# A change to a kernel

A Trainium2 kernel in raw Bass. Each change is traced through the code before it is run; then its result is given, and at the end why.

## The inputs

From the reference program:

~~~python
D_MODEL = 1024
BATCH = 1
SEQ = 128
DEPTH = 2
DEC_BATCH = 1
DEC_SEQ = 256
PAST_LEN = 128
GRID_W = 64
EPS = 1e-6
NEG_BIG = -1e30
ATTN_QBLK = 128
A_HEADS = 4
A_DIM = 32
ROPE_BASE = 10000.0
B_HEADS = 4
B_DK = 64
B_DV = 64
B_CHUNK = 32
C_HEADS = 4
C_DIM = 64
NA_WIN_H = 8
NA_WIN_W = 16
NA_QW = 16
NA_KW = NA_QW + NA_WIN_W
D_GROUPS = 4
D_GROUP_DIM = 64
A_W = A_HEADS * 2 * A_DIM
B_KW = B_HEADS * B_DK
B_VW = B_HEADS * B_DV
C_W = C_HEADS * C_DIM
D_W = D_GROUPS * D_GROUP_DIM
MIX_W = A_W + B_VW + C_W + D_W
PROJ_SPLITS = (A_W, A_W, A_W, B_KW, B_KW, B_KW, B_VW, B_VW, C_W, C_W, C_W, D_W)
PROJ_W = 3 * A_W + 3 * B_KW + 2 * B_VW + 3 * C_W + D_W
N_EXPERTS = 16
N_GROUPS = 4
TOP_K = 2
D_EXPERT = 512
kernel_name = "hybrid_dit_prefix_step"
_drawn_inputs = setup_inputs
def setup_inputs(seed: int = 0) -> dict:
    key = jax.random.key(seed)
    ks = jax.random.split(key, 26)
    f32 = jnp.float32
    nrm = lambda k, shape, s: jax.random.normal(k, shape, f32) * s
    return {
        "x_prompt": nrm(ks[0], (BATCH, SEQ, D_MODEL), 1.0),
        "x_sample": nrm(ks[1], (DEC_BATCH, DEC_SEQ, D_MODEL), 1.0),
        "cache_diff_k": nrm(ks[2], (DEC_BATCH, DEPTH, A_HEADS, PAST_LEN, 2 * A_DIM), 1.0),
        "cache_diff_v": nrm(ks[3], (DEC_BATCH, DEPTH, A_HEADS, PAST_LEN, 2 * A_DIM), 1.0),
        "cache_na_k": nrm(ks[4], (DEC_BATCH, DEPTH, C_HEADS, PAST_LEN, C_DIM), 1.0),
        "cache_na_v": nrm(ks[5], (DEC_BATCH, DEPTH, C_HEADS, PAST_LEN, C_DIM), 1.0),
        "state_hgrn": nrm(ks[6], (DEC_BATCH, DEPTH, 2, B_HEADS, B_DK, B_DV), 0.5),
        "c": nrm(ks[7], (DEC_BATCH, D_MODEL), 1.0),
        "c_ctx": nrm(ks[8], (D_MODEL,), 1.0),
        "norm1_g": 1.0 + nrm(ks[9], (DEPTH, D_MODEL), 0.05),
        "norm2_g": 1.0 + nrm(ks[10], (DEPTH, D_MODEL), 0.05),
        "ada_w": nrm(ks[11], (DEPTH, D_MODEL, 6 * D_MODEL), 0.5 * D_MODEL ** -0.5),
        "ada_b": nrm(ks[12], (DEPTH, 6 * D_MODEL), 0.02),
        "w_in": nrm(ks[13], (DEPTH, D_MODEL, PROJ_W), D_MODEL ** -0.5),
        "w_out": nrm(ks[14], (DEPTH, MIX_W, D_MODEL), MIX_W ** -0.5),
        "diff_lambda": nrm(ks[15], (DEPTH, 4, A_DIM), 0.1),
        "diff_subln_g": 1.0 + nrm(ks[16], (DEPTH, 2 * A_DIM), 0.05),
        "hgrn_lb_logits": nrm(ks[17], (DEPTH, 2, B_KW), 0.5),
        "hgrn_norm_g": 1.0 + nrm(ks[18], (DEPTH, B_DV), 0.05),
        "na_rpb": nrm(ks[19], (DEPTH, C_HEADS, 2 * NA_WIN_H - 1, 2 * NA_WIN_W - 1), 0.5),
        "router_w": nrm(ks[20], (D_MODEL, N_EXPERTS), D_MODEL ** -0.5),
        "router_b": nrm(ks[21], (N_EXPERTS,), 0.01),
        "moe_w_gate": nrm(ks[22], (DEPTH, N_EXPERTS, D_MODEL, D_EXPERT), D_MODEL ** -0.5),
        "moe_w_up": nrm(ks[23], (DEPTH, N_EXPERTS, D_MODEL, D_EXPERT), D_MODEL ** -0.5),
        "moe_w_down": nrm(ks[24], (DEPTH, N_EXPERTS, D_EXPERT, D_MODEL), D_EXPERT ** -0.5),
        "final_norm_g": 1.0 + nrm(ks[25], (D_MODEL,), 0.05),
    }
def setup_inputs(seed=0):
    import zlib
    import numpy as np
    out = dict(_drawn_inputs(seed))
    spreads = {}
    factors = {'state_hgrn': 8.0, 'hgrn_norm_g': 4.049}
    for name, (base, spread) in spreads.items():
        noise = np.random.default_rng([zlib.crc32(name.encode()), seed]).standard_normal(out[name].shape)
        drawn = base * np.exp(spread * noise) if base else spread * noise
        out[name] = __import__('jax').numpy.asarray(drawn.astype(out[name].dtype))
    for name, factor in factors.items():
        out[name] = (out[name] * factor).astype(out[name].dtype)
    return out
~~~

## The kernel

This version passes the check below. Parts that the changes do not touch are left out, as marked.

~~~python
import math
from contextlib import ExitStack
import numpy as np
import concourse.bass as bass
from concourse import mybir
F32 = mybir.dt.float32
U32 = mybir.dt.uint32
ALU = mybir.AluOpType
ACT = mybir.ActivationFunctionType
AX = mybir.AxisListType.X
P = 128
D = 1024
KC = D // P
L = 2
NT = 3
T = NT * P
H = 4
HP = 2
GRID_W = 64
EPS = 1e-6
NE = 16
FE = 512
FC = FE // P
BANKS = 8
SLOTS = 4
# ... lines 26 to 29 left out
DCOLS = 2 * NLEV * P + 4 * P + 2
TINY = 2.0 ** -60
RPB_H, RPB_W = 15, 31
# ... lines 33 to 48 stand in the diff
UNITS = [(t, hp) for t in range(NT) for hp in range(HP)]
ATT = ([("A", 0, h) for h in range(H)] + [("C", 0, h) for h in range(H)]
       + [(m, t, h) for m in "AC" for t in (1, 2) for h in range(H)])
BSLOTS = 2 * len(UNITS)
NSLOT_PROJ = 8
LAST_A = max(i for i, (m, _, _) in enumerate(ATT) if m == "A")
NORM_B, NORM_A = 3, LAST_A + 5
AQ, AK, AV, BV, BG, CV, DU = 0, 256, 512, 768, 1024, 1280, 1536
PTOK = 1792
def filler_jobs(l, at):
# ... lines 59 to 61 left out
    b = BETWEEN[l]
    return ([("row", *b[n])] if n < len(b) else []) + ([("mod", *b[n - 1])] if n else [])
def filler(l, at):
    kind, i = at
    n = i - NSLOT_PROJ if kind == "B" else BSLOTS - NSLOT_PROJ + (i - 1) // 3
# ... lines 67 to 72 stand in the diff
        jobs += [("row", l, j)] + ([("mod", *blocks[n - 1])] if n else [])
    return jobs + [("mod", *blocks[-1])]
def b_jobs(l, n):
    u, h2 = n // 2, n % 2
    jobs = [("kd", l, u)] if h2 == 0 else []
    jobs += [("gram", l, u, h2, g) for g in range(4)] + ([("kv", l, u)] if h2 == 0 else [])
    return jobs + filler_jobs(l, ("B", n))
# ... lines 80 to 95 stand in the diff
        if i < len(ATT):
            jobs += [("sc", l, i, m) for m in range(2 if ATT[i][0] == "A" else 1)]
        if 0 <= i - 2 < len(ATT):
            jobs += [("pT", l, i - 2)]
        if i >= 3:
            jobs += [("ao", l, i - 3)]
# ... lines 102 to 110 stand in the diff
    for l in range(L):
        for job in layer_jobs(l):
# ... lines 113 to 120 left out
def hybrid_step(nc, x_prompt, x_sample, cache_diff_k, cache_diff_v, cache_na_k, cache_na_v, state_hgrn, ada_w, ada_b,
# ... lines 122 to 125 left out
    with ExitStack() as ctx:
# ... lines 127 to 131 left out
        x = sb("x", [P, NT, D])
        hT = sb("hT", [P, KC, T])
        gate = sb("gate", [P, 2, D])
        big = sb("big", [P, 7168])
        dbuf = sb("dbuf", [P, 2 * DCOLS])
        bbuf = sb("bbuf", [P, 3852])
        mprod = sb("mprod", [P, 8, P])
        attT = sb("attT", [P, len(UNITS) * 2, P])
# ... lines 140 to 158 left out
        rtmp = sb("rtmp", [P, 512])
        small = sb("small", [P, 320])
        ps = ctx.enter_context(nc.psum_tensor("ps", [P, BANKS, 512], F32))
        def carve(buf, at, *shape):
            names = "abcde"[:len(shape)]
            v = buf[:, at:at + int(np.prod(shape))]
            if len(shape) == 1:
                return v
            return v.rearrange(f"p ({' '.join(names)}) -> p {' '.join(names)}", **dict(zip(names, shape)))
        def strided(v, offset, *dims):
            return bass.AP(v.tensor, v.offset + offset, [list(v.ap[0])] + [list(d) for d in dims])
        tok = carve(big, 0, NT, PTOK)
        cqT = carve(big, NT * PTOK, HP, T)
        ckT = carve(big, NT * PTOK + HP * T, HP, 4 * P)
        xn = carve(big, 0, NT, D)
        htok = carve(big, 0, NT, D)
        ybuf = carve(big, NT * D, 2, D)
        sS = carve(big, NT * D + 2 * D, FE)
        zb = carve(big, NT * D + 2 * D + FE, FE)
        yr = carve(big, 0, NT, 2, D)
        junk = carve(big, 2 * NT * D, D)
        qT = carve(bbuf, 0, HP, T)
# ... lines 181 to 186 left out
        Z = carve(dbuf, 0, 2, HP, T)
        E = carve(dbuf, 2 * HP * T, 2, HP, T)
        F = carve(dbuf, 4 * HP * T, 2, HP, T)
        dec = [dbuf[:, u * DCOLS:(u + 1) * DCOLS] for u in range(2)]
        prob = carve(dbuf, 0, 2, 2, T)
        wmix = carve(dbuf, 4 * T, 2, T)
        scb = carve(dbuf, 6 * T, 2, T)
        wT = carve(dbuf, 8 * T, 2, T)
        oB = carve(dbuf, 10 * T, NT * H, 64)
        squares = carve(mprod[:, :, :].rearrange("p a b -> p (a b)"), 0, NT * H, 64)
        xg = carve(dbuf, 0, 2, D)
        hTg = carve(dbuf, 2 * D, KC, P)
# ... lines 199 to 204 stand in the diff
        nkout = carve(rtmp, 0, H, 64)
        stout = carve(rtmp, 256, HP, 2, 64)
        o = [0]
        def cst(*shape):
            v = carve(const, o[0], *shape)
            o[0] += int(np.prod(shape))
            return v
# ... lines 212 to 266 left out
        landed = [sem(f"slot{s}_landed") for s in range(SLOTS)]
        d_x, d_const, d_par, d_row, d_out = (sem(n) for n in ("x_landed", "consts_landed", "params_landed", "rows_landed", "outputs_stored"))
        d_st, d_y = sem("scan_states_stored"), sem("y_stored")
# ... lines 270 to 288 left out
        s_rope, s_bias, s_mx, s_pr, s_w = (sem(n) for n in ("rope_done", "bias_masked", "neg_max_ready", "c_latent_probs_ready", "weights_ready"))
# ... lines 290 to 292 left out
        def bank(job, i=0):
            b, nth = place[job]
            return b, nth + i
        def begin(pe, job, i=0):
# ... lines 297 to 300 left out
        def ready(eng, job, i=0):
            b, nth = bank(job, i)
            eng.wait_ge(full[b], nth)
            return ps[:, b, :]
        def moved(eng, job, i=0):
            b, nth = bank(job, i)
            eng.wait_ge(free[b], nth)
        def release(eng, ins, job, i=0):
            b, nth = bank(job, i)
            ins.then_inc(free[b], 1)
            eng.wait_ge(free[b], nth)
        last_job = {}
# ... lines 313 to 319 stand in the diff
        EXPERT_LAST = ["a", "u", "dn1"]
        def exponents(eng, step, l, u):
            t, hp = UNITS[u]
            c2, out = C2[:, hp, t, :], dec[u % 2]
            for n, m in enumerate(LEVELS):
                M, nb = 2 * m, P // (2 * m)
                ref = strided(c2, m, [129, 2], [M, nb], [0, m])
                right, left = (strided(c2, 1 + o_, [P, 2], [M, nb], [1, m]) for o_ in (m, 0))
                step(eng.tensor_tensor(strided(out, n * 2 * P + m, [P, 2], [M, nb], [1, m]), right, ref, ALU.subtract))
                step(eng.tensor_tensor(strided(out, n * 2 * P, [P, 2], [M, nb], [1, m]), ref, left, ALU.subtract))
            at = NLEV * 2 * P
            step(eng.tensor_copy(out[:, at:at + P], c2[:, 1:129]))
            step(eng.tensor_copy(out[:, at + 3 * P:at + 4 * P], c2[:, 129:257]))
            step(eng.tensor_scalar(out[:, at + P:at + 2 * P], c2[:, 129:257], -1.0, c2[:, 257:258], ALU.mult, ALU.add))
            step(eng.tensor_scalar(out[:, at + 2 * P:at + 3 * P], c2[:, 1:129], -1.0, c2[:, 128:129], ALU.mult, ALU.add))
            eng.tensor_copy(out[:, at + 4 * P:at + 4 * P + 2], strided(c2, 128, [129, 2])).then_inc(s_diff, 1)
            eng.wait_ge(s_diff, l * len(UNITS) + u + 1)
# ... lines 337 to 348 left out
        def _(sp):
            sp.dma_start(par[:, :], params).then_inc(d_par, 16)
            for l in range(L):
# ... lines 352 to 372 left out
                def expert_block(e, i, q, first):
                    slot = (len(PRE[l]) + q) % SLOTS
# ... lines 375 to 383 left out
                    sp.dma_start(dst, src).then_inc(landed[slot], 16)
# ... lines 385 to 393 left out
                with sp.If(n_ov > 0):
                    with sp.Fori(0, n_ov) as r:
                        e = sp.value_load(ovt[0:1, bass.ds(r + 1, 1)], min_val=0, max_val=NE - 1)
                        for q, view in enumerate((gview, uview, dview)):
                            dst = ring[:, q, :].rearrange("p (k n) -> p k n", k=(KC, KC, FC)[q])
# ... lines 399 to 407 left out
        def _(pool):
# ... lines 409 to 421 left out
            for l in range(L):
# ... lines 423 to 425 left out
                    pool.dma_start(cachek[:, n, :, :], src[0, l].rearrange("h p d -> p h d")).then_inc(d_cache, 16)
                for hp in range(HP):
# ... lines 428 to 435 stand in the diff
                    pool.wait_ge(d_st, 16 * HP * 2 * l)
                    pool.wait_ge(d_out, 16 * 4 * l)
                qk = tok[:, 1:3, 0:512]
                for t in range(2):
                    v = qk[:, t, :].rearrange("p (g r) -> p g r", r=32)
                    pr = qk[:, t, :].rearrange("p (g r two) -> p g r two", r=16, two=2)
                    rr = rtmp[:, :].rearrange("p (g r two) -> p g r two", r=16, two=2)
                    sn = ropes[:, t, :].unsqueeze(1).broadcast_to([P, 16, 16])
                    step(pool.tensor_tensor(rr[:, :, :, 0], pr[:, :, :, 1], sn, ALU.mult))
                    step(pool.tensor_tensor(rr[:, :, :, 1], pr[:, :, :, 0], sn, ALU.mult))
                    step(pool.tensor_tensor(v, v, ropec[:, t, :].unsqueeze(1).broadcast_to([P, 16, 32]), ALU.mult))
# ... lines 447 to 457 stand in the diff
                    for qt in range(2):
                        for r2 in range(2):
# ... lines 460 to 466 left out
                moved(pool, ("cvdu", l, 0))
                for dst, c0 in ((new_diff_k, AK), (new_diff_v, AV), (new_na_v, CV)):
                    pool.dma_start(dst[0, l].rearrange("h p d -> p h d"),
                                   tok[:, 0, c0:c0 + 256].rearrange("p (h d) -> p h d", h=H)).then_inc(d_out, 16)
# ... lines 471 to 474 left out
                for n in range(HP * 2):
                    hp, d = n // 2, n % 2
                    pool.dma_start(new_state[0, l, d, 2 * hp:2 * hp + 2].rearrange("h k v -> (h k) v"),
                                   stout[:, hp, d, :]).then_inc(d_st, 16)
                for n, o_ in enumerate((oB, oA)):
# ... lines 480 to 490 left out
                    ins = pool.tensor_tensor(o_, o_, gsub[:, 1 - n, l, :].unsqueeze(1).broadcast_to([P, 12, 64]), ALU.mult)
                    if n == 0:
                        step(ins)
                        ob = o_.rearrange("p (t h) c -> p t (h c)", t=NT)
                        ins = pool.tensor_tensor(ob, ob, tok[:, :, BG:BG + 256], ALU.mult)
# ... lines 496 to 523 left out
                with pool.If(n_ov > 0):
                    for b in range(2):
                        pool.wait_ge(d_sc[b], 16 * (NE // 2) * (l + 1))
                    with pool.Fori(0, n_ov) as r:
                        row = pool.value_load(ovt[0:1, bass.ds(r + (1 + MAXOV), 1)], min_val=0, max_val=(NE - 1) * T + 2 * CAP)
                        pool.dma_start(lsto[:, :], table[bass.ds(row, CAP)]).then_inc(o_["list_landed"], 16)
# ... lines 530 to 543 left out
            pool.dma_start(gate[:, 0, :], final_norm_g.partition_broadcast(P)).then_inc(d_fin, 16)
            pool.wait_ge(d_st, 16 * HP * 2 * L)
        @block.scalar
        def _(act):
# ... lines 548 to 568 left out
            def gate_copy(l, which):
                for s in range(2):
# ... lines 571 to 577 stand in the diff
            def modulate(l, which):
                act.wait_ge(s_mod, 2 * l + which + 1)
                for k in range(1, KC, 2):
                    job = ("hT", 2 * l + which, k)
                    p = ready(act, job)
                    for s, (a, b) in enumerate(((0, P), (P, T))):
                        ins = act.activation(hT[:, k, a:b], p[:, a:b], ACT.Identity, scale=A1[:, which, k, s:s + 1],
# ... lines 585 to 587 left out
                    release(act, ins, job)
            def copy_out(dst, job, cols=None, src=None):
                p = ready(act, job)
                release(act, act.activation(dst, p[:, 0:cols] if src is None else src(p), ACT.Copy), job)
# ... lines 592 to 595 left out
            for l in range(L):
                sum_squares(2 * l)
                if l == 0:
                    for n in range(len(ADA_FIRST)):
                        row_copy([(0, j) for j in ADA_FIRST], n)
                modulate(l, 0)
                if l == 0:
# ... lines 603 to 621 stand in the diff
                    act.wait_ge(s_diff, l * len(UNITS) + u + 1)
                    act.activation(dec[u % 2], dec[u % 2], ACT.Exp).then_inc(s_dec, 1)
                def fill_in(at):
                    n = filler(l, at)
                    if n is not None and n < len(BETWEEN[l]):
                        row_copy(BETWEEN[l], n)
                def keys_out(u):
                    copy_out(kdT[:, u % 2, 0:2 if UNITS[u][0] == 0 else 1, :].rearrange("p a b -> p (a b)"), ("kd", l, u),
# ... lines 630 to 655 stand in the diff
                    copy_out(Ud[:, c, 256:768], ("du", l, c, 1), 512)
                for c in range(2):
                    copy_out(hT[:, 6 + c, :], ("dy", l, c), T)
# ... lines 659 to 669 stand in the diff
                                 src=lambda p: p[:, 0:P].rearrange("p (a b) -> p a b", a=HP))
                for hp in range(HP):
                    copy_out(aqT[:, hp, :], ("aT", l, 0, hp), T)
                for hp in range(HP):
                    copy_out(akT[:, hp, :], ("aT", l, 1, hp), 4 * P)
                for i in range(len(ATT) + 3):
                    if i < len(ATT):
# ... lines 677 to 679 left out
                        if i >= 2:
                            ready(act, ("pT", l, i - 2))
# ... lines 682 to 684 left out
                        else:
                            scale = 32 ** -0.5 if m == "A" else 64 ** -0.5
                            for mp in range(2 if m == "A" else 1):
                                p = ready(act, ("sc", l, i, mp))
                                release(act, act.activation(prob[:, i % 2, mp, 0:nk], p[:, 0:nk], ACT.Exp, scale=scale,
                                                            bias=nmx[:, i % 2, mp:mp + 1],
                                                            accum_out=sums[:, i % 2, mp:mp + 1]), ("sc", l, i, mp))
                    if 0 <= i - 2 < len(ATT):
                        nk = T if ATT[i - 2][1] else P
                        copy_out(wT[:, i % 2, 0:nk], ("pT", l, i - 2), nk)
                    if i >= 3:
                        m, t, h = ATT[i - 3]
                        p = ready(act, ("ao", l, i - 3))
                        act.wait_ge(s_w, l * len(ATT) + i - 2)
                        dst = (oA if m == "A" else oC)[:, t * H + h, :]
                        release(act, act.activation(dst, p[:, 0:64], ACT.Copy, scale=rsum[:, (i - 3) % 4, 0:1]), ("ao", l, i - 3))
                    fill_in(("AC", i))
                    if i == NORM_B + 1:
                        rstd_guess(12, 24, s_pss, 2 * l + 1, s_pln)
                    if i == NORM_A + 1:
                        rstd_guess(0, 12, s_pss, 2 * l + 2, s_pln)
                for c in range(1, 6, 2):
                    copy_out(hT[:, c, :], ("mT", l, c), T)
                ready(act, ("mod", *BETWEEN[l][-1]))
# ... lines 709 to 716 stand in the diff
                    moved(act, ("hb", l, t, 0))
# ... lines 718 to 723 stand in the diff
                    release(act, act.activation(dst, p, ACT.Copy), job, e)
                def expert(i, es, first=False, last=False):
# ... lines 726 to 730 left out
                    if not last:
                        p = ready(act, ("a", l), e)
                        release(act, act.activation(sS, p, ACT.Silu), ("a", l), e)
                    if not first:
                        p = ready(act, ("dn0", l), e - 1)
                        stored(act, l, i, es - 1)
                        release(act, act.activation(ybuf[:, (es - 1) % 2, 0:512], p, ACT.Copy, scale=gate_of(e - 1)), ("dn0", l), e - 1)
# ... lines 738 to 746 left out
                with act.If(n_ov > 0):
                    with act.Fori(0, n_ov) as r:
                        act.wait_ge(o_["tensor"], 4 * r + 2)
                        act.activation(sS, ps[:, 2, :], ACT.Silu).then_inc(o_["scalar"], 1)
            sum_squares(2 * L)
        @block.vector
        def _(dve):
# ... lines 754 to 764 left out
            def normalize(n):
                dve.wait_ge(s_ss, n + 1)
                dve.tensor_scalar(ms[:, 0:NT], ss[:, 0:NT], 1.0 / D, EPS, ALU.mult, ALU.add).then_inc(s_ms, 1)
# ... lines 768 to 776 left out
            def modulation(l, j):
                p = ready(dve, ("mod", l, j))
                b = par_ab[:, l, 4 * j:4 * j + 4].unsqueeze(2).broadcast_to([P, 4, 2])
                release(dve, dve.tensor_tensor(modv[:, l, 4 * j:4 * j + 4, :], p[:, 0:8].rearrange("p (c s) -> p c s", s=2), b, ALU.add), ("mod", l, j))
# ... lines 781 to 806 left out
            def operands(l, u):
                t, hp = UNITS[u]
                d_, q0, k0 = dec[u % 2], qT[:, hp, t * P:(t + 1) * P], kT[:, 0, hp, t * P:(t + 1) * P]
                dve.wait_ge(s_dec, l * len(UNITS) + u + 1)
# ... lines 811 to 824 left out
                dve.wait_ge(s_X, l * len(UNITS) + u + 1)
            def masked_scores(l, u, h2):
                dst = attT[:, 2 * u + h2, :]
                for half in range(2):
                    for g in (2 * half, 2 * half + 1):
                        n = min(4, GRAM - 4 * g)
                        p = ready(dve, ("gram", l, u, h2, g))
                        release(dve, dve.tensor_tensor(mprod[:, 4 * (g % 2):4 * (g % 2) + n, :],
                                                       p[:, 0:n * P].rearrange("p (a b) -> p a b", a=n),
                                                       mk[:, 4 * g:4 * g + n, :], ALU.mult), ("gram", l, u, h2, g))
# ... lines 835 to 841 left out
                dve.wait_ge(s_att, (l * len(UNITS) + u) * 2 + h2 + 1)
            def states(l, u):
                t, hp = UNITS[u]
                job = ("kv", l, u)
                p = ready(dve, job)
                if t == 0:
                    dve.wait_ge(s_rope, l + 1)
                else:
                    dve.wait_ge(d_state, 16 * 4 * (l + 1))
                for h2 in range(2):
                    r = slice(64 * h2, 64 * h2 + 64)
                    if t == 0:
                        ins = dve.tensor_copy(stout[r, hp, :, :], p[r, 0:2 * P].rearrange("p (d c) -> p d c", d=2)[:, :, 64 * h2:64 * h2 + 64])
                    else:
                        ins = dve.scalar_tensor_tensor(out=S1[r, hp, t - 1, :], in0=S0[r, hp, t - 1, :],
# ... lines 857 to 860 left out
                release(dve, ins, job)
# ... lines 862 to 868 left out
            for l in range(L):
                normalize(2 * l)
                if l == 0:
                    for j in ADA_FIRST:
                        modulation(0, j)
# ... lines 874 to 914 left out
                def fill_in(at):
                    n = filler(l, at)
                    if n:
                        modulation(*BETWEEN[l][n - 1])
# ... lines 919 to 932 left out
                for i in range(len(ATT) + 3):
# ... lines 934 to 974 left out
                    fill_in(("AC", i))
# ... lines 976 to 985 left out
                for c in range(0, 6, 2):
                    p = ready(dve, ("mT", l, c))
                    release(dve, dve.tensor_copy(hT[:, c, :], p[:, 0:T]), ("mT", l, c))
                gate_diagonals(l, 0)
                for s in range(2):
                    for b in range(2):
                        moved(dve, ("gbc", l, 0, s, b))
                for t in range(NT):
                    for b in range(2):
                        job = ("wo", l, b, t)
                        p = ready(dve, job)
                        release(dve, dve.tensor_tensor(mflat[:, 0:512], p, gate[:, min(t, 1), b * 512:(b + 1) * 512], ALU.mult), job)
                        xs = x[:, t, b * 512:(b + 1) * 512]
                        ins = dve.tensor_tensor(xs, xs, mflat[:, 0:512], ALU.add)
# ... lines 1000 to 1003 left out
                gate_diagonals(l, 1)
# ... lines 1005 to 1014 stand in the diff
                dve.wait_ge(s_re, l + 1)
# ... lines 1016 to 1043 left out
                p = ready(dve, ("pos", l))
                step(dve.tensor_tensor(posn, p[:, 0:NT * NE].rearrange("p (t e) -> p t e", t=NT),
                                       erow.unsqueeze(1).broadcast_to([P, NT, NE]), ALU.add))
                release(dve, dve.tensor_copy(cnt, p[:, NT * NE:(NT + 1) * NE]), ("pos", l))
                payf = pay[:, :, :, :].bitcast(F32)
                tmp3 = slotc.rearrange("p (t g) e -> p t (g e)", g=4)
                for k in range(2):
                    step(dve.tensor_tensor(tmp3, picks[k], posn, ALU.mult))
                    step(dve.tensor_reduce(slotf[:, :, k:k + 1], tmp3, AX, ALU.add))
# ... lines 1053 to 1058 stand in the diff
                step(dve.tensor_tensor_scan(pin, ones[:, 0:NE], novv, 0.0, ALU.mult, ALU.add))
# ... lines 1060 to 1079 left out
                def expert(i, es, first=False, last=False):
                    e = i * EXP_PER_BODY + es
                    if not last:
                        p = ready(dve, ("xt0", l), e)
                        release(dve, dve.tensor_copy(hTg[:, 0:4, :].rearrange("p a b -> p (a b)"), p), ("xt0", l), e)
                    if not first:
                        p = ready(dve, ("dn1", l), e - 1)
                        stored(dve, l, i, es - 1)
                        release(dve, dve.tensor_scalar(ybuf[:, (es - 1) % 2, 512:1024], p, gate_of(e - 1), None, ALU.mult), ("dn1", l), e - 1)
# ... lines 1089 to 1114 left out
                for s in range(2):
                    for b in range(2):
                        moved(dve, ("gbc", l, 1, s, b))
                for t in range(NT):
# ... lines 1119 to 1121 left out
                    step(dve.tensor_tensor(y, y, gate[:, min(t, 1), :], ALU.mult))
# ... lines 1123 to 1126 left out
            dve.tensor_tensor(xn, xn, gate[:, 0, :].unsqueeze(1).broadcast_to([P, NT, D]), ALU.mult).then_inc(s_y, 1)
        @block.tensor
        def _(pe):
            def slot(l, kind, j):
                n = BLOCK_NO[(kind, l, j)]
                pe.wait_ge(landed[n % SLOTS], 16 * (n // SLOTS + 1))
                return ring[:, n % SLOTS, :].rearrange("p (k n) -> p k n", k=KC)
# ... lines 1134 to 1139 left out
            def mod_rows(l, j):
                w, job = slot(l, "ada", j), ("row", l, j)
                p = begin(pe, job)
                for k in range(KC):
# ... lines 1144 to 1150 stand in the diff
                for c in range(4):
                    ins = pe.matmul(p[:, 2 * c:2 * c + 2], rows[:, b, c * P:(c + 1) * P], fold, start=True, stop=True)
                fill(ins, job)
            def gate_spread(l, which):
                for n in range(4):
                    job = ("gbc", l, which, n // 2, n % 2)
# ... lines 1157 to 1164 left out
            def hidden(n):
                pe.wait_ge(s_xn, n + 1)
                for k in range(KC):
                    transposes(("hT", n, k), [xn[:, t, k * P:(k + 1) * P] for t in range(NT)])
                for k in range(KC):
                    moved(pe, ("hT", n, k))
            def by_token(l, w, job, t, c0, c1):
                p = begin(pe, job)
                fill(matmuls(p[:, 0:c1 - c0], [(hT[:, k, t * P:(t + 1) * P], w[:, k, c0:c1]) for k in range(KC)]), job)
            def by_feature(l, w, job, c):
                p = begin(pe, job)
                fill(matmuls(p[:, 0:T], [(w[:, k, c * P:(c + 1) * P], hT[:, k, :]) for k in range(KC)]), job)
            pe.wait_ge(s_sc, 1)
            for l in range(L):
# ... lines 1179 to 1187 left out
                def fill_in(at):
                    n = filler(l, at)
                    if n is not None and n < len(BETWEEN[l]):
                        mod_rows(*BETWEEN[l][n])
                    if n:
                        mod_turn(*BETWEEN[l][n - 1], (n - 1) % 2)
                def b_products(n):
                    u, h2 = n // 2, n % 2
                    t, hp = UNITS[u]
                    d_, at = dec[u % 2], NLEV * 2 * P
                    dirs = (0, 1) if t == 0 else (t - 1,)
                    if n == 0:
                        for tt in range(NT):
                            moved(pe, ("bvg", l, tt))
                    if h2 == 0:
                        pe.wait_ge(s_X, l * len(UNITS) + u + 1)
                        transposes(("kd", l, u), [d_[:, at + (2 + d) * P:at + (3 + d) * P] for d in dirs])
                    r = slice(64 * h2, 64 * h2 + 64)
                    for g in range(4):
                        job = ("gram", l, u, h2, g)
                        p = begin(pe, job)
                        for k in range(4 * g, min(4 * g + 4, GRAM)):
                            if k < 2 * NLEV:
                                a = b = d_[r, k * P:(k + 1) * P]
                            else:
                                a, b = d_[r, at:at + P], qT[r, hp, t * P:(t + 1) * P]
                            ins = pe.matmul(p[:, (k % 4) * P:(k % 4 + 1) * P], a, b, start=True, stop=True)
                        fill(ins, job)
                    if h2 == 0:
                        job = ("kv", l, u)
                        p = begin(pe, job)
                        moved(pe, ("kd", l, u))
                        for k in range(len(dirs)):
                            ins = pe.matmul(p[:, k * P:(k + 1) * P], kdT[:, u % 2, k, :], tok[:, t, BV + hp * P:BV + (hp + 1) * P],
# ... lines 1222 to 1258 stand in the diff
                for c in range(2):
                    ch = slice(DU + c * P, DU + (c + 1) * P)
                    p = begin(pe, ("du", l, c, 0))
                    fill(pe.matmul(p[:, 0:256], tok[:, 0, ch], dftc, start=True, stop=True), ("du", l, c, 0))
                    p = begin(pe, ("du", l, c, 1))
                    fill(matmuls(p, [(tok[:, 1 + t, ch], dftl[:, t, :]) for t in range(2)]), ("du", l, c, 1))
# ... lines 1265 to 1271 left out
                pe.wait_ge(d_cache, 64 * (l + 1))
                transposes(("cc", l), [cachek[:, 2, 2 * hp:2 * hp + 2, :].rearrange("p a b -> p (a b)") for hp in range(HP)])
# ... lines 1274 to 1281 stand in the diff
                for t in range(NT):
                    for h2 in range(2):
# ... lines 1284 to 1286 left out
                        for hp in range(HP):
                            h = 2 * hp + h2
                            pairs = [(attT[:, 2 * (t * HP + hp) + h2, :], tok[:, t, BV + 64 * h:BV + 64 * h + 64])]
# ... lines 1290 to 1293 left out
                pe.wait_ge(s_rope, l + 1)
                for hp in range(HP):
                    transposes(("aT", l, 0, hp), [tok[:, t, AQ + hp * P:AQ + (hp + 1) * P] for t in range(NT)])
                for hp in range(HP):
                    kc = cachek[:, 0, 2 * hp:2 * hp + 2, :].rearrange("p a b -> p (a b)")
                    kt = [tok[:, t, AK + hp * P:AK + (hp + 1) * P] for t in range(NT)]
# ... lines 1300 to 1304 left out
                for hp in range(HP):
                    moved(pe, ("cq", l, hp))
                for i in range(len(ATT) + 3):
# ... lines 1308 to 1328 left out
                    if i >= 3:
                        m, t, h = ATT[i - 3]
                        c0 = AV if m == "A" else CV
# ... lines 1332 to 1335 left out
                        vt = [tok[:, tt, c0 + 64 * h:c0 + 64 * h + 64] for tt in range(NT)]
                        v = [cachek[:, 1 if m == "A" else 3, h, :], vt[1], vt[2]] if t else [vt[0]]
                        fill(matmuls(p[:, 0:64], [(w_[:, n * P:(n + 1) * P], v[n]) for n in range(len(v))]), job)
                    fill_in(("AC", i))
# ... lines 1340 to 1349 left out
                    moved(pe, ("dy", l, c))
                gate_spread(l, 0)
# ... lines 1352 to 1359 stand in the diff
                job = ("rt", l)
                p = begin(pe, job)
                pe.wait_ge(d_row, 16 * 5)
# ... lines 1363 to 1374 stand in the diff
                    def block_of(c, q):
                        n = n0 + 3 * c + q
                        pe.wait_ge(landed[n % SLOTS], i * (16 * 3 * EXP_PER_BODY // SLOTS) + 16 * (n // SLOTS + 1))
                        return ring[:, n % SLOTS, :].rearrange("p (k n) -> p k n", k=(KC, KC, FC)[q])
# ... lines 1379 to 1388 left out
                    if not first:
                        moved(pe, ("u", l), e - 1)
                        turn("zt", e - 1, [zb[:, f * P:(f + 1) * P] for f in range(FC)])
# ... lines 1392 to 1397 left out
                    if not first:
                        w = block_of(es - 1, 2)
                        moved(pe, ("zt", l), e - 1)
                        for b in range(2):
                            p = begin(pe, (f"dn{b}", l), e - 1)
                            fill(matmuls(p, [(zTg[:, f, :], w[:, f, b * 512:(b + 1) * 512]) for f in range(FC)]), (f"dn{b}", l), e - 1)
# ... lines 1404 to 1439 left out
def constants():
# ... lines 1441 to 1451 left out
    pos = np.arange(2 * P)
# ... lines 1453 to 1466 left out
def slot_words():
    empty = np.tile(np.array([0, NOWHERE, 0, 0], np.uint32), (P, NE * T // P))
    tok, k = np.arange(T), np.arange(2)
# ... lines 1470 to 1511 left out
~~~

## The check

Each version is built for the chip and then run in the instruction-level simulator with its race detector on. The run must end, and the outputs must be finite and agree with the reference within bounds. A version can fail by a data race, a semaphore race, a deadlock, NaN or inf, wrong values, a read of memory that it has not written, or a refusal by the build. The simulator fills memory that was never written with NaN and refuses most reads of bytes that still belong to an earlier tile.

## Change 1, to the kernel above

~~~diff
--- before.py
+++ after.py
@@ -33,16 +33,17 @@
 RPER = 2 * GRID_W - 1
 ADA_FIRST = [0, 1, 2, 3]
 ADA_REST = list(range(4, 12))
-WIN_ORDER = [1, 2, 3, 0, 4, 5]
+WIN_ORDER = [2, 1, 3, 0, 4, 5]
 EXP_PER_BODY = 4
 CAP = P
 MAXOV = 5
 NOWHERE = 1 << 20
 EJOBS = ["xt0", "xt1", "zt", "a", "dn0", "dn1", "u"]
 NBODY = NE // EXP_PER_BODY
-BETWEEN = [[(l, j) for j in ADA_REST] + [(l + 1, j) for j in ADA_FIRST if l + 1 < L] for l in range(L)]
+BETWEEN = [[(l, j) for j in ADA_REST] for l in range(L)]
+AHEAD = [[(l + 1, j) for j in ADA_FIRST if l + 1 < L] for l in range(L)]
 PRE = [[("ada", 0, j) for j in ADA_FIRST if l == 0] + [("win", l, j) for j in WIN_ORDER]
-       + [("ada", m, j) for m, j in BETWEEN[l]] + [("wout", l, j) for j in range(2)] for l in range(L)]
+       + [("ada", m, j) for m, j in BETWEEN[l]] + [("wout", l, j) for j in range(2)] + [("ada", m, j) for m, j in AHEAD[l]] for l in range(L)]
 FIRST_BLOCK = [sum(len(PRE[m]) + 3 * NE for m in range(l)) for l in range(L)]
 BLOCK_NO = {blk: FIRST_BLOCK[l] + n for l in range(L) for n, blk in enumerate(PRE[l])}
 assert all(len(p) % SLOTS == 0 for p in PRE) and 3 * NE % SLOTS == 0 and 3 * EXP_PER_BODY % SLOTS == 0
@@ -67,6 +68,9 @@
     if n < 0 or n > len(BETWEEN[l]) or (kind == "AC" and i % 3 != 1):
         return None
     return n
+def ahead_jobs(l, n):
+    b = AHEAD[l]
+    return ([("row", *b[n])] if n < len(b) else []) + ([("mod", *b[n - 1])] if 0 < n <= len(b) else [])
 def pipelined(blocks):
     jobs = []
     for n, (l, j) in enumerate(blocks):
@@ -80,16 +84,15 @@
 def layer_jobs(l):
     jobs = pipelined([(0, j) for j in ADA_FIRST]) if l == 0 else []
     jobs += [("hT", 2 * l, k) for k in range(KC)]
+    jobs += [("z", l, d, hp) for d in range(2) for hp in range(HP)]
     jobs += [("bq", l, 0), ("bq", l, 1)] + [("av", l, t) for t in range(NT)]
-    jobs += [("z", l, d, hp) for d in range(2) for hp in range(HP)]
-    jobs += [("bvg", l, t) for t in range(NT)] + [("aqk", l, t) for t in range(NT)]
-    jobs += b_jobs(l, 0) + b_jobs(l, 1) + [("cq", l, hp) for hp in range(HP)]
-    jobs += b_jobs(l, 2) + b_jobs(l, 3) + [("ck", l, hp) for hp in range(HP)] + b_jobs(l, 4) + b_jobs(l, 5)
-    jobs += [("cvdu", l, 0), ("cvdu", l, 1)] + b_jobs(l, 6) + b_jobs(l, 7) + [("cvdu", l, 2)]
+    jobs += [("bvg", l, t) for t in range(NT)] + [("aqk", l, 0)] + b_jobs(l, 0) + b_jobs(l, 1)
+    jobs += [("aqk", l, 1), ("aqk", l, 2)] + b_jobs(l, 2) + b_jobs(l, 3) + [("cq", l, hp) for hp in range(HP)]
+    jobs += b_jobs(l, 4) + b_jobs(l, 5) + [("ck", l, hp) for hp in range(HP)] + b_jobs(l, 6) + b_jobs(l, 7)
+    jobs += [("cvdu", l, 0), ("cvdu", l, 1)] + b_jobs(l, 8) + b_jobs(l, 9) + [("cvdu", l, 2)]
     jobs += [("du", l, c, w) for c in range(2) for w in range(2)] + [("dy", l, c) for c in range(2)]
     jobs += [("cc", l), ("nk", l)]
-    for n in range(NSLOT_PROJ, BSLOTS):
-        jobs += b_jobs(l, n)
+    jobs += b_jobs(l, 10) + b_jobs(l, 11)
     jobs += [("bo", l, t, h2) for t in range(NT) for h2 in range(2)]
     jobs += [("aT", l, w, hp) for w in range(2) for hp in range(HP)]
     for i in range(len(ATT) + 3):
@@ -102,9 +105,10 @@
         jobs += filler_jobs(l, ("AC", i))
     jobs += [("mT", l, c) for c in range(6)] + [("gbc", l, 0, s, b) for s in range(2) for b in range(2)]
     jobs += [("wo", l, b, t) for t in range(NT) for b in range(2)]
-    jobs += [("gbc", l, 1, s, b) for s in range(2) for b in range(2)]
-    jobs += [("hT", 2 * l + 1, k) for k in range(KC)] + [("hb", l, t, b) for t in range(NT) for b in range(2)]
-    jobs += [("rt", l), ("pos", l)]
+    gbc = [("gbc", l, 1, s, b) for s in range(2) for b in range(2)]
+    hb = [("hb", l, t, b) for t in range(NT) for b in range(2)]
+    jobs += ahead_jobs(l, 0) + gbc + ahead_jobs(l, 1) + [("hT", 2 * l + 1, k) for k in range(KC)]
+    jobs += ahead_jobs(l, 2) + hb + [("rt", l)] + ahead_jobs(l, 3) + [("pos", l)] + ahead_jobs(l, 4)
     return jobs
 def place_jobs():
     place, n, uses = {}, 0, [0] * BANKS
@@ -199,6 +203,7 @@
         zTg = carve(dbuf, 2 * D + KC * P, FC, P)
         mflat = mprod[:, :, :].rearrange("p a b -> p (a b)")
         diag = carve(mflat, 0, 2, 4, P)
+        rows2 = carve(dbuf, 2 * D + KC * P + FC * P, 2, 512)
         rows = gate[:, 0, :].rearrange("p (b n) -> p b n", b=2)
         lamt = carve(mflat, 0, L, 4, 32)
         Ud = carve(hT[:, :, :].rearrange("p a b -> p (a b)"), 0, 2, 768)
@@ -313,7 +318,7 @@
         for l in range(L):
             for j in ADA_FIRST + ADA_REST:
                 last_job[("ada", l, j)] = ("row", l, j)
-            for j, job in zip(WIN_ORDER, [("av", l, 2), ("z", l, 1, 1), ("bvg", l, 2), ("aqk", l, 2), ("ck", l, 1), ("cvdu", l, 2)]):
+            for j, job in zip(WIN_ORDER, [("z", l, 1, 1), ("av", l, 2), ("bvg", l, 2), ("aqk", l, 2), ("ck", l, 1), ("cvdu", l, 2)]):
                 last_job[("win", l, j)] = job
             for j in range(2):
                 last_job[("wout", l, j)] = ("wo", l, j, NT - 1)
@@ -428,8 +433,13 @@
                     for d in range(2):
                         pool.dma_start(S0[:, hp, d, :], state_hgrn[0, l, d, 2 * hp:2 * hp + 2].rearrange("h k v -> (h k) v")).then_inc(d_state, 16)
                 if l == 0:
-                    ready(pool, ("z", 0, 1, 1))
+                    ready(pool, ("av", 0, 2))
                     pool.dma_start(skew, rpb_pad.unsqueeze(1).broadcast_to([L * H * RPB_H, GRID_W, RPER])).then_inc(d_skew, 16)
+                def later_exponents(u):
+                    ready(pool, ("gram", l, u - 2, 1, 3))
+                    exponents(pool, step, l, u)
+                later_exponents(2)
+                later_exponents(3)
                 for t in range(NT):
                     moved(pool, ("aqk", l, t))
                 if l:
@@ -447,11 +457,8 @@
                     step(pool.tensor_tensor(pr[:, :, :, 0], pr[:, :, :, 0], rr[:, :, :, 0], ALU.subtract))
                     step(pool.tensor_tensor(pr[:, :, :, 1], pr[:, :, :, 1], rr[:, :, :, 1], ALU.add))
                 pool.engine_nop().then_inc(s_rope, 1)
-                def later_exponents(u):
-                    ready(pool, ("gram", l, u - 2, 1, 3))
-                    exponents(pool, step, l, u)
-                for u in range(2, len(UNITS)):
-                    later_exponents(u)
+                later_exponents(4)
+                later_exponents(5)
                 if l == 0:
                     pool.wait_ge(d_skew, 16)
                 for h in range(H):
@@ -571,7 +578,7 @@
                     for b in range(2):
                         p = ready(act, ("gbc", l, which, s, b))
                         release(act, act.activation(gate[:, s, b * 512:(b + 1) * 512], p, ACT.Copy), ("gbc", l, which, s, b))
-            def row_copy(blocks, n):
+            def row_copy(blocks, n, rows=rows):
                 if n >= 2:
                     ready(act, ("mod", *blocks[n - 2]))
                 copy_out(rows[:, n % 2, :], ("row", *blocks[n]), 512)
@@ -603,19 +610,15 @@
                     act.wait_ge(s_lbl, 1)
                     act.activation(lbe, lbe, ACT.Exp).then_inc(s_lbe, 1)
                     act.activation(lme, lm2, ACT.Exp).then_inc(s_lbe, 1)
-                for hp in range(HP):
-                    p = ready(act, ("bq", l, hp))
-                    release(act, act.activation(qT[:, hp, :], p[:, 0:T], ACT.Silu), ("bq", l, hp))
-                for t in range(NT):
-                    copy_out(tok[:, t, AV:AV + 256], ("av", l, t), 256)
                 for d in range(2):
                     for hp in range(HP):
                         moved(act, ("z", l, d, hp))
                 act.activation(E, Z, ACT.Exp, scale=-1.0).then_inc(s_e, 1)
-                for t in range(NT):
-                    p = ready(act, ("bvg", l, t))
-                    act.activation(tok[:, t, BV:BV + 256], p[:, 0:256], ACT.Copy)
-                    release(act, act.activation(tok[:, t, BG:BG + 256], p[:, 256:512], ACT.Silu), ("bvg", l, t))
+                for hp in range(HP):
+                    p = ready(act, ("bq", l, hp))
+                    release(act, act.activation(qT[:, hp, :], p[:, 0:T], ACT.Silu), ("bq", l, hp))
+                for t in range(NT):
+                    copy_out(tok[:, t, AV:AV + 256], ("av", l, t), 256)
                 act.wait_ge(s_f, l + 1)
                 act.activation(F, F, ACT.Ln).then_inc(s_lf, 1)
                 def decays(u):
@@ -630,26 +633,37 @@
                              (2 if UNITS[u][0] == 0 else 1) * P)
                 def by_tokens(job, c0, t):
                     copy_out(tok[:, t, c0:c0 + 512], (job, l, t), 512)
+                def values_out(t):
+                    p = ready(act, ("bvg", l, t))
+                    act.activation(tok[:, t, BV:BV + 256], p[:, 0:256], ACT.Copy)
+                    release(act, act.activation(tok[:, t, BG:BG + 256], p[:, 256:512], ACT.Silu), ("bvg", l, t))
+                values_out(0)
+                values_out(1)
+                decays(0)
+                values_out(2)
+                decays(1)
                 by_tokens("aqk", 0, 0)
+                keys_out(0)
                 by_tokens("aqk", 0, 1)
-                decays(0)
                 by_tokens("aqk", 0, 2)
-                keys_out(0)
-                decays(1)
+                decays(2)
+                keys_out(1)
                 for hp in range(HP):
                     copy_out(cqT[:, hp, :], ("cq", l, hp), T)
-                decays(2)
-                keys_out(1)
+                decays(3)
+                keys_out(2)
                 for hp in range(HP):
                     p = ready(act, ("ck", l, hp))
                     step(act.activation(ckT[:, hp, 0:P], p[:, 0:P], ACT.Copy))
                     release(act, act.activation(ckT[:, hp, 2 * P:4 * P], p[:, P:T], ACT.Copy), ("ck", l, hp))
-                decays(3)
-                keys_out(2)
+                decays(4)
+                keys_out(3)
                 by_tokens("cvdu", CV, 0)
                 by_tokens("cvdu", CV, 1)
-                decays(4)
-                keys_out(3)
+                decays(5)
+                keys_out(4)
+                fill_in(("B", 8))
+                fill_in(("B", 9))
                 by_tokens("cvdu", CV, 2)
                 for c in range(2):
                     copy_out(Ud[:, c, 0:256], ("du", l, c, 0), 256)
@@ -659,11 +673,9 @@
                 copy_out(ckT[:, :, P:2 * P], ("cc", l), src=lambda p: p[:, 0:256].rearrange("p (a b) -> p a b", a=HP))
                 act.wait_ge(s_rope, l + 1)
                 copy_out(rtmp[:, 0:256], ("nk", l), 256)
-                decays(5)
-                for u in range(NSLOT_PROJ // 2, len(UNITS)):
-                    keys_out(u)
-                    fill_in(("B", 2 * u))
-                    fill_in(("B", 2 * u + 1))
+                keys_out(5)
+                fill_in(("B", 10))
+                fill_in(("B", 11))
                 for t in range(NT):
                     for h2 in range(2):
                         copy_out(oB[:, t * H + h2:(t + 1) * H:2, :], ("bo", l, t, h2),
@@ -709,8 +721,14 @@
                 gate_copy(l, 0)
                 act.wait_ge(d_out, 16 * 4 * (l + 1))
                 sum_squares(2 * l + 1)
+                def row_ahead(n):
+                    if n < len(AHEAD[l]):
+                        row_copy(AHEAD[l], n, rows2)
+                row_ahead(0)
                 gate_copy(l, 1)
+                row_ahead(1)
                 modulate(l, 1)
+                row_ahead(2)
                 for t in range(NT):
                     copy_out(htok[:, t, 512:], ("hb", l, t, 1))
                 for t in range(NT):
@@ -718,6 +736,7 @@
                 act.dma_start(hrow.rearrange("(t p) d -> p t d", p=P), htok).then_inc(d_hrow, 16)
                 act.wait_ge(s_rl, l + 1)
                 act.activation(score, logit, ACT.Exp, scale=-1.0).then_inc(s_re, 1)
+                row_ahead(3)
                 act.wait_ge(d_lst, 16 * (l + 1))
                 def copy(dst, job, e):
                     p = ready(act, job, e)
@@ -1005,10 +1024,14 @@
                 scales(l, 1)
                 dve.wait_ge(d_out, 16 * 4 * (l + 1))
                 normalize(2 * l + 1)
+                if AHEAD[l]:
+                    modulation(*AHEAD[l][0])
                 modulate(l, 1)
                 for t in range(NT):
                     p = ready(dve, ("hb", l, t, 0))
                     release(dve, dve.tensor_copy(htok[:, t, 0:512], p), ("hb", l, t, 0))
+                if AHEAD[l]:
+                    modulation(*AHEAD[l][1])
                 p = ready(dve, ("rt", l))
                 release(dve, dve.tensor_copy(logit, p[:, 0:NT * NE].rearrange("p (t e) -> p t e", t=NT)), ("rt", l))
                 dve.engine_nop().then_inc(s_rl, 1)
@@ -1053,6 +1076,8 @@
                     step(dve.tensor_tensor(tmp3, picks[k], gates, ALU.mult))
                     step(dve.tensor_reduce(payf[:, :, k, 2:3], tmp3, AX, ALU.add))
                 dve.tensor_copy(slotu[:, :, :], slotf).then_inc(s_pay, 1)
+                for blk in AHEAD[l][2:]:
+                    modulation(*blk)
                 step(dve.tensor_scalar(novv, cnt, float(CAP), None, ALU.is_gt))
                 step(dve.tensor_scalar(ex2, cnt, float(2 * CAP), None, ALU.is_gt))
                 step(dve.tensor_tensor(novv, novv, ex2, ALU.add))
@@ -1144,7 +1169,7 @@
                     c = 32 * (k % 4)
                     ins = pe.matmul(p[c:c + 32, :], scp[:, k, :], w[:, k, :], start=(k < 4), stop=(k >= 4), tile_position=(0, c))
                 fill(ins, job)
-            def mod_turn(l, j, b):
+            def mod_turn(l, j, b, rows=rows):
                 job = ("mod", l, j)
                 p = begin(pe, job)
                 moved(pe, ("row", l, j))
@@ -1222,37 +1247,40 @@
                                             start=True, stop=True)
                         fill(ins, job)
                     fill_in(("B", n))
-                w = slot(l, "win", 1)
-                for hp in range(HP):
-                    by_feature(l, w, ("bq", l, hp), 2 + hp)
-                for t in range(NT):
-                    by_token(l, w, ("av", l, t), t, 0, 256)
                 w = slot(l, "win", 2)
                 for d in range(2):
                     for hp in range(HP):
                         by_feature(l, w, ("z", l, d, hp), 2 * d + hp)
+                w = slot(l, "win", 1)
+                for hp in range(HP):
+                    by_feature(l, w, ("bq", l, hp), 2 + hp)
+                for t in range(NT):
+                    by_token(l, w, ("av", l, t), t, 0, 256)
                 w = slot(l, "win", 3)
                 for t in range(NT):
                     by_token(l, w, ("bvg", l, t), t, 0, 512)
                 w = slot(l, "win", 0)
-                for t in range(NT):
-                    by_token(l, w, ("aqk", l, t), t, 0, 512)
+                by_token(l, w, ("aqk", l, 0), 0, 0, 512)
                 b_products(0)
                 b_products(1)
+                for t in (1, 2):
+                    by_token(l, w, ("aqk", l, t), t, 0, 512)
+                b_products(2)
+                b_products(3)
                 w = slot(l, "win", 4)
                 for hp in range(HP):
                     by_feature(l, w, ("cq", l, hp), hp)
-                b_products(2)
-                b_products(3)
+                b_products(4)
+                b_products(5)
                 for hp in range(HP):
                     by_feature(l, w, ("ck", l, hp), 2 + hp)
-                b_products(4)
-                b_products(5)
+                b_products(6)
+                b_products(7)
                 w = slot(l, "win", 5)
                 for t in (0, 1):
                     by_token(l, w, ("cvdu", l, t), t, 0, 512)
-                b_products(6)
-                b_products(7)
+                b_products(8)
+                b_products(9)
                 by_token(l, w, ("cvdu", l, 2), 2, 0, 512)
                 for t in range(NT):
                     moved(pe, ("cvdu", l, t))
@@ -1274,8 +1302,8 @@
                 for hp in range(HP):
                     moved(pe, ("ck", l, hp))
                 transposes(("nk", l), [ckT[:, hp, 0:P] for hp in range(HP)])
-                for n in range(NSLOT_PROJ, BSLOTS):
-                    b_products(n)
+                b_products(10)
+                b_products(11)
                 for u in range(len(UNITS)):
                     moved(pe, ("kv", l, u))
                 pe.wait_ge(s_att, 2 * len(UNITS) * (l + 1))
@@ -1352,8 +1380,17 @@
                 for t in range(NT):
                     for b in range(2):
                         by_token(l, slot(l, "wout", b), ("wo", l, b, t), t, 0, 512)
+                def ahead(n):
+                    b = AHEAD[l]
+                    if n < len(b):
+                        mod_rows(*b[n])
+                    if 0 < n <= len(b):
+                        mod_turn(*b[n - 1], (n - 1) % 2, rows2)
+                ahead(0)
                 gate_spread(l, 1)
+                ahead(1)
                 hidden(2 * l + 1)
+                ahead(2)
                 for t in range(NT):
                     for b in range(2):
                         transposes(("hb", l, t, b), [hT[:, k, t * P:(t + 1) * P] for k in range(4 * b, 4 * b + 4)])
@@ -1363,12 +1400,14 @@
                 for t in range(NT):
                     ins = matmuls(p[:, t * NE:(t + 1) * NE], [(hT[:, k, t * P:(t + 1) * P], wrt[:, k, :]) for k in range(KC)])
                 fill(ins, job)
+                ahead(3)
                 job = ("pos", l)
                 p = begin(pe, job)
                 pe.wait_ge(s_sel, l + 1)
                 for t in range(NT):
                     matmuls(p[:, t * NE:(t + 1) * NE], [(ones, selm[:, b, :]) for b in range(t)] + [(tri, selm[:, t, :])])
                 fill(matmuls(p[:, NT * NE:(NT + 1) * NE], [(ones, selm[:, b, :]) for b in range(NT)]), job)
+                ahead(4)
                 n0 = FIRST_BLOCK[l] + len(PRE[l])
                 def expert(i, es, first=False, last=False):
                     e = i * EXP_PER_BODY + es
~~~

### Trace

1. Hunks in diff order, without judgement.
- Constants: `WIN_ORDER` starts with 2, 1. `BETWEEN` keeps only `ADA_REST`. `AHEAD` holds the four (1, j) blocks for l = 0 and nothing for l = 1. `PRE` puts them after `wout` (ring slots, `landed`).
- `ahead_jobs` is new. `layer_jobs` gets a new order of z/bq/av, aqk, b_jobs and the tail (PSUM bank placement).
- `rows2` is a new view of `dbuf`. The `last_job` pairs are swapped.
- Pool: `skew` waits on `("av", 0, 2)`. `later_exponents(2)` and `(3)` move ahead of rope, and (4), (5) stay after it (`s_diff`, `s_rope`).
- Act: `row_copy` takes `rows`. The E exponential precedes bq/av, and values, decays, keys and tokens are reordered. `row_ahead` is new.
- DVE: `modulation(*AHEAD...)` at three places.
- PE: `mod_turn` takes `rows`, the products are reordered, `ahead(n)` is new.

2. Ring. `len(PRE[0])` = 4+6+8+2+4 = 24 and `len(PRE[1])` = 6+8+2 = 16, both multiples of 4. For l = 0: win2 is block 4, win1 5, win3 6, win0 7, win4 8, win5 9, ada4 10, ada5 11. Does PE take ada4 while win5 is still held? Yes: `b_products(8)` comes before `("cvdu", l, 2)`. Block 10 is in slot 2, freed by bvg 2; block 9 is in slot 1. Nothing collides. Wout is 18 and 19, ahead 20 to 23, in slots 0 to 3. Blocks 22 and 23 follow `("wo", 0, b, 2)`, which is issued before `ahead(0)`. The load order is consistent with PE's use.

3. The `last_job` zip pairs win 2 with `("z", l, 1, 1)` and win 1 with `("av", l, 2)`. These are the last uses in the new PE code. Closed.

4. Bytes of `rows2`. Its start is 2048+1024+512 = 3584 elements and its length 1024, so it ends at 4608. `F` ends at 6·2·384 = 4608 in the same `dbuf`, so the range is in bounds. It overlaps `wT` (3072..3840) and `oB` (3840..4608). Act writes it first in `row_ahead(0)`, after `gate_copy(l, 0)`, and PE issues those `gbc` matmuls after the mT transposes that consume `oB`. `xg`, `hTg` and `zTg` end at 3584, so the expert views are disjoint. Reuse of half n%2 waits `ready(act, ("mod", *blocks[n - 2]))`. Closed by those lines.

5. PE order against `layer_jobs`. PE issues z, bq, av, bvg, aqk 0, b0, b1, aqk 1, aqk 2, b2, b3, cq, b4, b5, ck, b6, b7, cvdu 0/1, b8, b9, cvdu 2, du, dy, cc, nk, b10, b11. The list is the same. In the tail, `ahead(n)` issues row n then mod n-1, and `ahead_jobs` lists the same pair. Order agrees.

6. Fillers. n = 0..3 fall on B 8..11, then AC gives n = 4 at i = 1 up to n = 8 at i = 13, where only mod runs. Act calls `fill_in` for B 8, 9, 10, 11. Complete.

7. Act and PE at the start of B. Does PE's `moved(pe, ("bvg", l, 2))` in `b_products(0)` wait on something that waits on PE? Act does `values_out(0)`, `values_out(1)`, `decays(0)`, `values_out(2)`. `decays(0)` needs `s_diff` 1, whose producer's call on DVE is left out. Its inputs are the z results, which PE has already produced. No cycle appears in the printed lines.

8. Pool's moved exponents. Layer 0: `later_exponents(2)` does `ready(pool, ("gram", l, 0, 1, 3))`, filled in `b_products(1)`. `later_exponents(3)` does `ready(pool, ("gram", l, 1, 1, 3))`, the last gram of `b_products(3)`. Only afterwards come `moved(pool, ("aqk", l, t))`, the rope arithmetic and `pool.engine_nop().then_inc(s_rope, 1)`. So `s_rope` reaches l+1 only after `gram(l,1,1,3)` is filled. Who needs `s_rope` earlier than that?

9. DVE's `states(l, u)`: `p = ready(dve, job)`, then `if t == 0: dve.wait_ge(s_rope, l + 1)`, then the copy into `stout` (carved from `rtmp` at 256, which rope uses as scratch), then `release(dve, ins, job)`. `UNITS[0]` = (0, 0) and `UNITS[1]` = (0, 1), so u = 0 and u = 1 both take the t = 0 branch. Hence the bank of `("kv", 0, 0)` is not freed before `s_rope` = 1, that is, before `gram(0,1,1,3)` is full.

10. Can PE reach `gram(0,1,1,3)` with that bank held? Count jobs from kv(0) as 0: gram(0,0,1,0..3) are 1..4, aqk 1 is 5, aqk 2 is 6, kd(1) is 7, gram(0,1,0,0) is 8, gram(0,1,0,1..3) are 9..11, kv(1) is 12, gram(0,1,1,0..3) are 13..16. `place_jobs` starts with `n` and `uses = [0] * BANKS`; its placement lines are left out. If n counts jobs round the 8 banks, job 8 takes the bank of kv(0), and `begin` has to wait for its previous use to be freed. PE then stops at gram(0,1,0,0), before gram(0,1,1,3).

11. Does the finding depend on that rotation? kv(1) is held by the same wait. The next use of either held bank would have to come more than 16 and 4 jobs later respectively. A rotation over 8 banks cannot give the first. Independently, DVE runs in order: `operands(l, 1)` must give `s_X` = 2 before PE starts kd(1). If `states(l, 0)` stands before it on DVE, the same cycle closes sooner. That call order is left out, but the bank path does not need it.

12. Earlier version for contrast: rope waited only on `moved(pool, ("aqk", l, t))`, and all three aqk jobs preceded `b_products(0)`. So `s_rope` came without any gram. The cycle is new: Pool waits for PE's gram(0,1,1,3), PE for the bank of kv(0), DVE for `s_rope`, and `s_rope` for Pool.

13. Remaining places. Moving the `skew` wait to `("av", 0, 2)` matches the now later of the two jobs. DVE's AHEAD modulations use (1,0) after hT begins, (1,1) after hb, and (1,2), (1,3) after `s_pay`. mod (1,2) is issued in `ahead(3)`, before pos, and its release comes after DVE has consumed pos. No job stands between mod (1,2) and pos, so no bank is needed again. No further fault there.

14. Weighing. The cycle of steps 8 to 10 involves only waits on values and in-order queues, so it does not depend on timing, and it arises in layer 0 before any output is stored. No race or wrong value is met earlier in the printed lines. The forecast is a run that stops with Pool, DVE and PE waiting on one another; the one reservation is the unprinted placement body.

Verdict before the run: it deadlocks (chance of passing: 6 in 100).

### Result

The version deadlocked.

~~~text
DeadlockException: Deadlock detected!
simulate(): machine quiescent with 20 timeline(s) still parked — deadlock:
  core 0 I-1525: parked on SemWait { wait: SyncWait { sync_type: semaphore, id: 101, ant_name: Some("bank1_filled"), wait_mode: sem_ge_imm, wait_value: Some(6), wait_reg: None }, receive_overhead_ns: 8 }
  core 0 I-3375: parked on SemWait { wait: SyncWait { sync_type: semaphore, id: 183, ant_name: Some("rope_done"), wait_mode: sem_ge_imm, wait_value: Some(1), wait_reg: None }, receive_overhead_ns: 7 }
  core 0 I-511: parked on SemWait { wait: SyncWait { sync_type: semaphore, id: 102, ant_name: Some("bank2_filled"), wait_mode: sem_ge_imm, wait_value: Some(7), wait_reg: None }, receive_overhead_ns: 35 }
[cut]
~~~

## Trying a fix

Steps 8 to 11 found this. `rope_done` >= 1 is DVE's `s_rope` wait in `states`. Counting round eight banks, `bank2_filled` 7 is likely Pool's `gram(0,1,1,3)`; `bank1_filled` 6 is likely Act's `kd(1)`, step 11's sooner closure. Moving only `later_exponents(3)` after rope breaks both.

~~~diff
--- before.py
+++ after.py
@@ -440,5 +440,4 @@
                     exponents(pool, step, l, u)
                 later_exponents(2)
-                later_exponents(3)
                 for t in range(NT):
                     moved(pool, ("aqk", l, t))
@@ -458,4 +457,5 @@
                     step(pool.tensor_tensor(pr[:, :, :, 1], pr[:, :, :, 1], rr[:, :, :, 1], ALU.add))
                 pool.engine_nop().then_inc(s_rope, 1)
+                later_exponents(3)
                 later_exponents(4)
                 later_exponents(5)
~~~

Before rope, Pool now needs only `gram(l,0,1,3)` and the three aqk copies, all issued before `kd(1)` and none needing the bank of `kv(0)`. The `s_diff` order stays 2, 3, 4, 5, and Act's `decays(3)` needs `gram(l,1,1,3)`, reachable once DVE is free. The risk is a later fault that the deadlock hid, in the left-out DVE order, the skew buffer or the tail with `rows2`; the printed waits there appear consistent. Chance of passing: 77 in 100.

The patched version passed the check.

The pass confirms that `later_exponents(3)` ahead of rope was the fault and that unit 2 may stay there; the patched version was not run on a chip. It cures the cycle and gives up unit 3's place before rope. The forecast's "Pool now needs only" is too narrow: `exponents` and Act's aqk copies also wait on `s_diff`, and in layer 1 Pool waits on `d_st` and `d_out`. If the placement is a rotation over eight banks, `gram(0,0,1,3)`, aqk 1 and aqk 2 of layer 0 also reuse banks of unit 0's first gram products, which DVE's `masked_scores` must free first. DVE's call order is left out, so that part rests on the pass and not on printed lines. The tail was tested only together with the rest.

## Why change 1 failed

The deciding rule, from the code: an engine's stream passes no wait until its value is reached. Before the change, rope stood ahead of all of Pool's exponents, so `s_rope` rested on no gram product of its own layer, and DVE's wait in `states` could not hold back its own producer. A chip would hang too (not run), since the Trainium skill's page on debugging hangs names unsatisfiable semaphore waits as a cause.

The trace in hindsight. The forecast was right, and steps 8 and 9 decided it. Step 10 is false in where PE halts: "PE then stops at gram(0,1,0,0)". The parked wait for `bank1_filled` 6 fits kd of unit 1, one job earlier (41, not 42), so PE had likely not filled even that. Step 12 repeats this halt with "PE for the bank of kv(0)", and its "rope waited only on" leaves out layer 1's waits on `d_st` and `d_out`, which rest on the layer before. The distances of step 10 hold: 34 + 8 = 42 and 34 + 16 = 50, and the printed values 6 and 7 fit an 8-bank rotation, though the placement body is not printed. Step 11 named the likely earlier closure, through `s_X`, but rested on DVE's left-out call order. Step 13 misplaces one call, without effect on the forecast: it puts (1,0) "after hT begins", but DVE's `modulation(*AHEAD[l][0])` stands before `modulate(l, 1)`, and PE's `ahead(1)` stands before `hidden(2 * l + 1)`. Step 14 kept placement as "the one reservation"; the `s_X` path would not need it. The patched version's pass agrees with step 13 that no further fault followed.

To carry over. When work that waits on a later PE product is moved ahead of a semaphore increment on the same engine, list every wait on that semaphore and check that none holds back the PE product, through a PSUM bank release or an operand.
